# A change to a kernel

A Trainium2 kernel in Tile. Each change is traced through the code before it is run; then its result is given, and at the end why.

## The inputs

From the reference program:

~~~python
D_MODEL = 2048
BATCH = 1
SEQ = 256
DEPTH = 2
CHUNK = 64
Q_BLOCK = 128
HEAD_DIM = 128
N_HEADS = D_MODEL // HEAD_DIM
SB_HEADS = N_HEADS // 2
DIFF_HEADS = N_HEADS - SB_HEADS
SB_DIM = HEAD_DIM
DIFF_QK_DIM = HEAD_DIM // 2
DIFF_V_DIM = HEAD_DIM
ROT_DIM = DIFF_QK_DIM // 4
ROPE_THETA = 500000.0
SB_WIDTH = SB_HEADS * SB_DIM
DIFF_QK_WIDTH = DIFF_HEADS * 2 * DIFF_QK_DIM
DIFF_V_WIDTH = DIFF_HEADS * DIFF_V_DIM
MIX_WIDTH = SB_WIDTH + DIFF_V_WIDTH
IN_WIDTH = 3 * SB_WIDTH + 2 * DIFF_QK_WIDTH + DIFF_V_WIDTH
D_FF = (-(-8 * D_MODEL // 3) + 255) // 256 * 256
EPS = 1e-6
kernel_name = "stickbreak_diffattn_hybrid_encoder"
_drawn_inputs = setup_inputs
def setup_inputs(seed: int = 0) -> dict:
    key = jax.random.key(seed)
    ks = jax.random.split(key, 16)
    f32 = jnp.float32
    def nrm(k, shape, fan_in):
        return jax.random.normal(k, shape, f32) * (fan_in ** -0.5)
    def gain(k, shape):
        return 1.0 + 0.02 * jax.random.normal(k, shape, f32)
    return {
        "x": jax.random.normal(ks[0], (BATCH, SEQ, D_MODEL), f32),
        "w_in": nrm(ks[1], (DEPTH, D_MODEL, IN_WIDTH), D_MODEL),
        "w_o": nrm(ks[2], (DEPTH, MIX_WIDTH, D_MODEL), MIX_WIDTH),
        "sb_out_norm": gain(ks[3], (DEPTH, SB_HEADS, SB_DIM)),
        "diff_subln": gain(ks[4], (DEPTH, DIFF_HEADS, DIFF_V_DIM)),
        "lambda_q1": 0.1 * jax.random.normal(ks[5], (DEPTH, DIFF_QK_DIM), f32),
        "lambda_k1": 0.1 * jax.random.normal(ks[6], (DEPTH, DIFF_QK_DIM), f32),
        "lambda_q2": 0.1 * jax.random.normal(ks[7], (DEPTH, DIFF_QK_DIM), f32),
        "lambda_k2": 0.1 * jax.random.normal(ks[8], (DEPTH, DIFF_QK_DIM), f32),
        "pre_mix_norm": gain(ks[9], (DEPTH, D_MODEL)),
        "post_mix_norm": gain(ks[10], (DEPTH, D_MODEL)),
        "pre_ffn_norm": gain(ks[11], (DEPTH, D_MODEL)),
        "post_ffn_norm": gain(ks[12], (DEPTH, D_MODEL)),
        "w_gate": nrm(ks[13], (DEPTH, D_MODEL, D_FF), D_MODEL),
        "w_up": nrm(ks[14], (DEPTH, D_MODEL, D_FF), D_MODEL),
        "w_down": nrm(ks[15], (DEPTH, D_FF, D_MODEL), D_FF),
    }
def setup_inputs(seed=0):
    import zlib
    import numpy as np
    out = dict(_drawn_inputs(seed))
    spreads = {}
    factors = {'sb_out_norm': 3.381, 'diff_subln': 4.005, 'post_ffn_norm': 3.664}
    for name, (base, spread) in spreads.items():
        noise = np.random.default_rng([zlib.crc32(name.encode()), seed]).standard_normal(out[name].shape)
        drawn = base * np.exp(spread * noise) if base else spread * noise
        out[name] = __import__('jax').numpy.asarray(drawn.astype(out[name].dtype))
    for name, factor in factors.items():
        out[name] = (out[name] * factor).astype(out[name].dtype)
    return out
~~~

## The kernel

This version passes the check below. Parts that the changes do not touch are left out, as marked.

~~~python
import math
from contextlib import ExitStack, nullcontext
import concourse.bass as bass
import concourse.tile as tile
from concourse import mybir
from concourse._compat import with_exitstack
from concourse.masks import make_identity
F32 = mybir.dt.float32
F32R = mybir.dt.float32r
BF16 = mybir.dt.bfloat16
AF = mybir.ActivationFunctionType
ALU = mybir.AluOpType
AX = mybir.AxisListType
PSUM = bass.MemoryType.PSUM
P = 128
D = 2048
S = 256
L = 2
NT = S // P
KT = D // P
NH = 8
FF = 5632
CW = 512
EPS = 1e-6
NEG = -1e30
LOOKAHEAD = 4
PACE = 2
DEFER_ACT = 7
URGENT = 50
# ... lines 30 to 38 stand in the diff
FORMS_AT = {(2, 1): 2, (2, 3): 3}
SEVEN = (2, 4, 5, 6)
FIRST_SEVEN = (6,)
FIRST_ORDER = (0, 1, 3, 2, 7, 4, 6, 5)
NEXT_SEVEN = (5, 6)
MORE_SEVEN = (2, 3, 4, 5, 6)
HELPED_ONCE = (2, FF // CW - 1)
# ... lines 46 to 69 left out
def weight_order():
    order = []
    def queue(*blocks):
        order.append(blocks)
        return len(order) - 1
    def queue_pair(name, l, kp, c):
        return queue((name, l, 2 * kp, c), (name, l, 2 * kp + 1, c))
    roles = {}
    def queue_phase(key, name, l, kps, cc):
        for some in in_twos(kps):
            roles[queue(*((name, l, 2 * kp + 1, cc[1]) for kp in some))] = "u1", key, some
            for kp in some:
                roles[queue(*((name, l, 2 * kp, c) for c in cc))] = "first", key, (kp,)
        for some in in_twos(kps):
# ... lines 84 to 90 stand in the diff
            if n:
                queue_phase(("in", l, n), "w_in", l, IN_SEVENS[n], (ca, cb))
            for kp in IN_PLAIN[n]:
# ... lines 94 to 106 stand in the diff
                lay["up"][c, kp] = queue_pair("w_up", l, kp, c)
                if kp in gate_sevens(c):
                    sevens.add(lay["up"][c, kp])
        for half in range(2):
            cc = (2 * half, 2 * half + 1)
            order_d = [(c, kp) for kp in range(FF // P // 2) for c in cc]
            if half == 1 and l + 1 < L:
                order_d[-len(DOWN_LATE) :] = DOWN_LATE
            for c, kp in order_d:
                lay["down"][c, kp] = queue_pair("w_down", l, kp, c)
# ... lines 117 to 123 stand in the diff
    out = np.zeros((len(order), P, 2 * CW), np.float32)
    for i, (o, blocks) in enumerate(zip(out, order)):
        by_block = o.reshape(P, 2, CW).transpose(1, 0, 2)
        for j, (name, l, k, c) in enumerate(blocks):
            by_block[j] = inputs[name][l, k * P : (k + 1) * P, c * CW : (c + 1) * CW]
    return out
class Rooms:
    PASSING = ("a", "ah", "al", "w", "ra", "rb")
    SUMS = ("sh", "sl")
# ... lines 133 to 145 left out
    def tile(self, *args, **kw):
        for tags, pool in ((self.PASSING, self.passing), (self.SUMS, self.sums), (self.LATE, self.late)):
            if kw["tag"] in tags:
                return pool.tile(*args, **kw)
        return self.lasting.tile(*args, **kw)
# ... lines 151 to 169 left out
):
    nc = tc.nc
    const = ctx.enter_context(tc.tile_pool(name="const", bufs=1))
    small = ctx.enter_context(tc.tile_pool(name="small", bufs=4))
    wpool = ctx.enter_context(tc.tile_pool(name="wpool", bufs=1))
    ps = ctx.enter_context(tc.tile_pool(name="ps", bufs=1, space=PSUM))
    def acc_bank(name):
        return ps.tile([P, CW], F32, tag="acc", bufs=4, name=name)
    def bank(name):
        return ps.tile([P, CW], F32, tag="b", bufs=3, name=name)
    def last_bank(name):
        return ps.tile([P, CW], F32, tag="o", bufs=1, name=name)
# ... lines 182 to 188 stand in the diff
        for c in range(1, FF // CW):
            for n in (1, 2)[: 1 if c in HELPED_ONCE else 2]:
                helped[lay["gate"][c, gate_order(c)[n]]] = n == 1
    newest_seven = [None]
    jobs = []
    jobs_to = []
    for i in range(len(order)):
        role, _, kps = roles.get(i, (None, None, None))
        parts = 1 + len(kps[1]) if role == "last g1" else {"u1": 0, "first": 2}.get(role, 1)
        jobs += [(i, n) for n in range(parts)]
        jobs_to.append(len(jobs))
    ready = {}
    blocks, kept_u1 = {}, {}
    raws, loads = [], []
    fed = [0]
    def fetch(upto):
        while len(raws) < min(upto, len(stream)):
            i = len(raws)
            for j in range(i, min(i + EARLY + 1, mix_raw[3])):
                if j in sevens and j not in sums:
                    summed(j)
            if i in sevens:
                raws.append(sums[i])
                continue
            if i + 1 in sevens:
                g = mix_raw[0].tile([P, 2, CW], F32, tag="G", bufs=mix_raw[1], name=f"G{i}")
                with not_ahead(i):
                    loads.append(nc.sync.dma_start(g, stream[i]))
                raws.append(g)
                continue
            role, key, kps = roles.get(i, (None, None, None))
# ... lines 220 to 241 stand in the diff
    def summed(i):
        sums[i] = mix_raw[0].tile([P, 2, CW], F32, tag="T", bufs=mix_raw[2], name=f"T{i}")
        with not_ahead(i):
            loads.append(nc.sync.dma_start(sums[i], stream[i]))
        nc.gpsimd.dma_start(sums[i][:, 0, :], stream[i - 1][:, 0, :], accum_op=ALU.add)
    mix_pool = [None]
    mix_raw = [None, 0, 0, 0]
    def mixed_weights(i):
# ... lines 250 to 271 stand in the diff
        t2 = u[:, 1, :]
        nc.vector.tensor_tensor(out=t2, in0=t2, in1=u[:, 0, :], op=ALU.subtract)
        nc.vector.tensor_tensor(out=g, in0=g, in1=t2.unsqueeze(1).to_broadcast([P, 2, CW]), op=ALU.add)
        split(th2, tl2, t2)
        split(th[:, 0:2, :], tl[:, 0:2, :], g)
        t2 = th2, tl2
        return {"b22": b22, "t1": t1, "t2": t2, "t3": t3, "t4": t4}
    def split_tile(nm):
        hi = wpool.tile([P, 2, CW], F32R, tag="hi", bufs=6, name=f"hi{nm}")
        return hi, wpool.tile([P, 2, CW], F32R, tag="lo", bufs=6, name=f"lo{nm}")
    def rest_of(lo, src, hi):
        with behind():
            rests.append(nc.vector.tensor_tensor(out=lo, in0=src, in1=hi.bitcast(F32), op=ALU.subtract))
    def first_part(i, n, key, kp):
        raw, u1 = raws[i], kept_u1[key, kp]
        mine = blocks.setdefault((key, kp), {})
        hi, lo = split_tile(f"{i}_{n}")
        if n == 0:
            nc.vector.tensor_tensor(out=raw[:, 1, :], in0=raw[:, 0, :], in1=raw[:, 1, :], op=ALU.add)
            nc.scalar.activation(hi, raw, AF.Copy)
            nc.vector.tensor_tensor(out=u1[:, 1, :], in0=u1[:, 0, :], in1=raw[:, 1, :], op=ALU.subtract)
            rest_of(lo, raw, hi)
            names = "g0", "t1"
        else:
            nc.vector.tensor_tensor(out=raw[:, 1, :], in0=raw[:, 0, :], in1=u1[:, 1, :], op=ALU.add)
            for j, src in enumerate((u1[:, 1, :], raw[:, 1, :])):
# ... lines 298 to 300 left out
        for j, name in enumerate(names):
            mine[name] = hi[:, j, :], lo[:, j, :]
    def second_part(i, n, key, kps, every):
        raw = raws[i]
        hi, lo = split_tile(f"{i}_{n}")
        if n == 0:
            for j, kp in enumerate(kps):
                t2 = kept_u1[key, kp][:, 1, :]
                nc.vector.tensor_tensor(out=t2, in0=raw[:, j, :], in1=t2, op=ALU.add)
            src, hi, lo = (part[:, 0 : len(kps), :] for part in (raw, hi, lo))
            names = [(kp, "g1") for kp in kps]
        else:
            src = kept_u1[key, every[n - 1]]
# ... lines 314 to 316 left out
        for j, (kp, name) in enumerate(names):
            blocks[key, kp][name] = hi[:, j, :], lo[:, j, :]
    def feed(upto):
        fetch(upto)
        feed_jobs(jobs_to[min(upto, len(stream)) - 1])
    def feed_jobs(upto):
        while fed[0] < min(upto, len(jobs)):
            i, n = jobs[fed[0]]
            fetch(i + 1)
            raw = raws[i]
            fed[0] += 1
            if i in roles:
                role, key, kps = roles[i]
                if role == "first":
                    first_part(i, n, key, kps[0])
# ... lines 332 to 338 stand in the diff
            nc.scalar.activation(hi, raw, AF.Copy)
            ready[i] = (hi, lo)
            if i in helped:
                rest = nc.gpsimd.tensor_tensor(out=lo, in0=raw, in1=hi.bitcast(F32), op=ALU.subtract)
                if helped[i]:
                    tc.add_manual_dep(rest.ins, newest_seven[0].ins.name, AFTER, reason="the shared port")
                continue
            rest_of(lo, raw, hi)
    def rounded_next():
        i = jobs[fed[0]][0]
        fetch(i + 1)
        raw = raws[i]
        hi = wpool.tile([P, 2, CW], F32R, tag="hi", bufs=6, name=f"hi{i}")
        nc.scalar.activation(hi, raw, AF.Copy)
        lo = wpool.tile([P, 2, CW], F32R, tag="lo", bufs=6, name=f"lo{i}")
        ready[i] = (hi, lo)
        fed[0] += 1
        def rest(eng=nc.vector):
            r = eng.tensor_tensor(out=lo, in0=raw, in1=hi.bitcast(F32), op=ALU.subtract)
            if eng is nc.vector:
                rests.append(r)
# ... lines 360 to 362 left out
    held = [None, 0]
    follows, newest_rest = {}, {}
    def in_row(i):
        return tc.issue_after(follows[i].ins) if i in follows else nullcontext()
    def behind():
        if held[1] == 0:
            return nullcontext()
        held[1] -= 1
        return tc.issue_after(held[0].ins)
    def after_rests():
        return tc.issue_after(rests[-1].ins)
    def in_turn():
        return tc.issue_after(loads[-1].ins)
    def weights(i, ahead):
        feed_jobs(jobs_to[i] + ahead)
        return ready[i]
# ... lines 379 to 384 left out
    kept = ctx.enter_context(tc.tile_pool(name="kept", bufs=1, space=bass.MemoryType.DRAM))
# ... lines 386 to 392 left out
    def put_away(nm, n):
        if n == 0:
            away.append(kept.tile([P, NT, D], F32, name=f"away_{nm}"))
# ... lines 396 to 399 left out
    def late_room(shape, name, dtype=F32):
        return rooms.tile(shape, dtype, tag="late", name=name)
    def early_room(shape, name, dtype=F32):
        return rooms.tile(shape, dtype, tag="early", name=name)
# ... lines 404 to 410 left out
    idle = wpool.tile([P, CW], BF16, tag="lo", bufs=6, name="idle")
# ... lines 412 to 494 left out
    def rest_of_x(pb, t, cg, g0, tiles, js=range(4)):
# ... lines 496 to 506 left out
    def transposed(t, g0, tiles, cols=range(4)):
# ... lines 508 to 512 left out
        return [x_pool[0].tile([P, 2, S], F32R, tag="xT", bufs=KT, name=f"{nm}_{k}") for k in range(KT)]
    def squares_of(t, pool, nm, part, hs, behind=None):
# ... lines 515 to 520 left out
    def inv_rms(t, pool, nm, parts=None, part=None):
        ss = small.tile([P, 1], F32, tag="ssx", name=f"ssx_{nm}_{t}")
        if part is None:
            part = part_sums(t, nm)
# ... lines 525 to 536 left out
    def banks_for(n, ticks, held=False):
# ... lines 538 to 558 left out
    def unit(accs, stat, i, kp, toks, first, last, ahead=LOOKAHEAD):
        hi, lo = weights(i, ahead)
        for kk in range(2):
            tick()
            k = 2 * kp + kk
            for t in toks:
                st = stat[k]
                sh, sl = st[:, 0, t * P : (t + 1) * P], st[:, 1, t * P : (t + 1) * P]
                a = accs[t]
                nc.tensor.matmul(a, sh, hi[:, kk, :], start=first and kk == 0, stop=False, skip_group_check=open_sums[0])
                nc.tensor.matmul(a, sh, lo[:, kk, :], start=False, stop=False, skip_group_check=open_sums[0])
                nc.tensor.matmul(a, sl, hi[:, kk, :], start=False, stop=last and kk == 1, skip_group_check=open_sums[0])
    def squared(pool, src, ssm, c, t, nm):
        junk = pool.tile([P, CW], F32, tag="t2", name=f"jm_{nm}_{t}_{c}")
        nc.scalar.activation(junk, src, AF.Square, accum_out=ssm[t][:, c : c + 1])
    def gained(src, mg, gpost, c, t):
        nc.vector.tensor_tensor(out=mg[t, c // 2][:, c % 2, :], in0=src, in1=gpost[:, c * CW : (c + 1) * CW], op=ALU.mult)
    def shared_added(acc, mg, c, t):
        m = mg[t, c // 2][:, c % 2, :]
        nc.vector.tensor_tensor(out=m, in0=acc, in1=m, op=ALU.add)
        return m
    def evac_sum(pool, acc, mg, ssm, gpost, c, t, nm, summed=False):
# ... lines 581 to 583 left out
    def root_of(ssm, t, nm):
        tot = small.tile([P, 6], F32, tag="tot", name=f"tot_{nm}_{t}")
        three, most, half, ms, u, r = (tot[:, j : j + 1] for j in range(6))
# ... lines 587 to 597 left out
    def rescaled(mg, t, c, r):
        sl = x_part(t, c * CW, CW)
        nc.vector.scalar_tensor_tensor(out=sl, in0=mg[t, c // 2][:, c % 2, :], scalar=r, in1=sl, op0=ALU.mult, op1=ALU.add)
    def rescale(mg, ssm, t, nm, then=None, newest=None):
# ... lines 602 to 611 left out
        for c in range(4):
            if halves and c == 0:
                continue
            if halves and c == 3:
                for a in (0, CW // 2):
                    sl = x_part(t, c * CW + a, CW // 2)
# ... lines 618 to 631 left out
    def norm_pair(pool, ob, mix, mixed, h0, gcol, nm):
# ... lines 633 to 639 left out
        on = pool.tile([P, 4, P], F32, tag="t2", name=f"on_{nm}")
# ... lines 641 to 650 left out
        if nm[0] == "d":
            both = early_room([P, 2, 2, S], f"mix_{nm}", F32R)
        for j in range(2):
            mix[h0 + j] = both[:, j] if nm[0] == "d" else pool.tile([P, 2, S], F32R, tag="mixs", bufs=NH, name=f"mix_{nm}_{j}")
# ... lines 655 to 670 left out
    def attend(pool, kind, l, g, st, mix, mixed):
        for hp in range(2):
# ... lines 673 to 688 left out
            g0 = (64 if kind == "sb" else 80) + l * NH + h0
            yield from norm_pair(pool, ob, mix, mixed, h0 + (0 if kind == "sb" else NH), g0, nm)
    def stick_weights(pool, l, g, st):
        q, k = st["q"], st["k"]
        for hp in range(2):
# ... lines 694 to 720 left out
            ah = pool.tile([P, 2 * (S + P)], F32R, tag="ah", bufs=1, name=f"ah_{nm}")
            nc.scalar.activation(ah, a, AF.Copy)
            al = pool.tile([P, 2 * (S + P)], F32R, tag="al", bufs=1, name=f"al_{nm}")
# ... lines 724 to 818 left out
    def opening(pool, accs, xT, stats, sums_of, settle):
        xr = []
        def load():
            kp = len(xr)
            xr.append(pool.tile([P, 2, S], F32, tag="tok", name=f"xr{kp}"))
# ... lines 824 to 835 left out
        xr.append(pool.tile([P, 2, S], F32, tag="tok", name="xr0"))
# ... lines 837 to 839 left out
        both = []
        for i in range(2):
            both.append((
                wpool.tile([P, 2, CW], F32, tag="raw", bufs=4, name=f"raw{i}"),
                wpool.tile([P, 2, CW], F32R, tag="hi", bufs=6, name=f"hi{i}"),
                wpool.tile([P, 2, CW], F32R, tag="lo", bufs=6, name=f"lo{i}"),
# ... lines 846 to 861 left out
        for kp in range(KT // 2):
# ... lines 863 to 876 left out
    def first_stats(pool, rs):
        parts = []
        for t in range(NT):
            for h in range(0, 4, 2):
                both = early_room([P, 2, CW], f"x0_{t}_{h}")
# ... lines 882 to 893 left out
    def eight_in(accs, xT, l, cc, kp, toks, first, last, ahead=LOOKAHEAD):
# ... lines 895 to 902 left out
    def pair_forms(pool, spool, bufs, tiles, kp, nm, **kw):
        f = pool.tile([P, 2, S], F32, tag="t2", name=f"f{nm}_{kp}")
        for kk in range(2):
            st = tiles[2 * kp + kk]
            nc.vector.tensor_tensor(out=f[:, kk, :], in0=st[:, 0, :].bitcast(F32), in1=st[:, 1, :].bitcast(F32), op=ALU.add)
        return token_sums(pool, spool, bufs, f[:, 0, 0:P], f[:, 1, 0:P], f[:, 0, P:S], f[:, 1, P:S], f"{nm}_{kp}", **kw)
    def mixer_in(pool, l, rs, xT, mix, mixed, began):
        heads = {}
        forms, forms_o = {}, {}
        mix_pool[0] = pool.sums
        def sums_of(kp):
            forms[kp] = pair_forms(pool, pool.sums, len(IN_SEVENS[-1]), xT, kp, f"in{l}")
        for n, cc in enumerate(PAIRS):
            banks = began[0] if n == 0 and began else four_banks(n == 0, [f"in{l}_{c}_{t}" for t in range(NT) for c in cc])
            alone = n == len(PAIRS) - 1
            toks = {}
            def settle(t):
                with tc.high_priority(offset=URGENT):
                    for col, c in enumerate(cc):
# ... lines 922 to 924 left out
                        if kind in (2, 5):
                            if t == 0:
                                st["half"] = pool.tile([P, NT, CW], F32, tag="v", bufs=2, name=f"v{l}_{c}")
                            nc.scalar.activation(st["half"][:, t, :], src, AF.Copy, scale=rs[t][:, 0:1])
                            if t == 1:
                                st["v"] = st["half"]
                            continue
# ... lines 932 to 937 left out
            def flip(c, toks):
# ... lines 939 to 943 left out
                key = "q" if kind in (0, 3) else "k"
                tT = st[key] = pool.tile([P, 4, S], F32, tag="qk", bufs=4, name=f"{key}T{l}_{c}")
                for t in range(NT):
# ... lines 947 to 951 left out
                    nc.scalar.copy(tT[:, :, t * P : (t + 1) * P], pb.rearrange("p (h q) -> p h q", h=4))
                    yield 2
                st[key + "done"] = True
                if "qdone" in st and "kdone" in st:
                    if kind < 3:
                        start(stick_weights(pool, l, g, st))
                        start(attend(pool, "sb", l, g, st, mix, mixed))
                    else:
                        start(diff_weights(pool, l, g, st, ((range(4), 0),)))
                        start(diff_weights(pool, l, g, st, ((range(2), 1), (range(2, 4), 1))), 4)
                        start(attend(pool, "df", l, g, st, mix, mixed))
            if n == 0 and l == 0:
                opening(pool, banks, xT, first_stats(pool, rs), sums_of, settle)
# ... lines 965 to 971 stand in the diff
                    phased(banks, forms, xT, ("in", l, n), IN_SEVENS[n], [w[:, i, :] for i in range(3)])
                for j, kp in enumerate(kps):
                    last = j == len(kps) - 1
                    if n == 0 and 2 <= j < 4:
                        sums_of(j - 2)
                    if (n, j) in FORMS_AT:
                        sums_of(FORMS_AT[n, j])
                    if n == 0 and 3 <= j < 7:
                        put_away(f"in{l}", j - 3)
                    if n == 0 and j < 3:
                        continue
                    if n == 0 and j == 3:
                        for t in range(NT):
                            squares_of(t, pool, f"in{l}", began[1][t], (2, 3), began[2])
                        rs += [inv_rms(t, pool, f"in{l}", part=began[1][t]) for t in range(NT)]
                        scales(rs)
                    if last:
                        for t in range(NT):
                            eight_in(banks, xT, l, cc, kp, (t,), False, last)
                            settle(t)
                    else:
                        eight_in(banks, xT, l, cc, kp, range(NT), False, last)
                    if ahead and heads[0, 1].keys() >= {"qdone", "kdone"}:
                        kp = ahead.pop(0)
                        forms_o[kp] = pair_forms(pool, pool, 4, mix, kp, f"o{l}", tags=("tok", "tok"))
                for kp in ahead:
                    run_until(lambda: mixed >= {2 * kp, 2 * kp + 1})
                    forms_o[kp] = pair_forms(pool, pool, 4, mix, kp, f"o{l}", tags=("tok", "tok"))
# ... lines 1000 to 1005 left out
    def phased(banks, sums, tiles, key, kps, w):
        x11, x12, x21, x22 = banks
        job = next(n for n, (i, _) in enumerate(jobs) if roles.get(i, (0, 0))[:2] == ("first", key))
        def products(kp, *names):
            feed_jobs(job + 6 + next(n for n, left in enumerate(unread) if left))
            a11, a12, a22 = pair_blocks(tiles, kp)
            s1, s2, s3, s4 = sums[kp]
            todo = {
                "g0": (x11, a11), "t1": (x12, s1), "t2": (x22, s2), "t3": (x21, s3),
                "g1": (x11, a12), "b22": (x12, s4), "t4": (x21, a22),
            }
            for name in names:
# ... lines 1018 to 1021 left out
                product(bank, stat, blocks[key, kp][name], name not in begun, False)
                begun.add(name)
# ... lines 1024 to 1027 left out
        for kp in kps:
# ... lines 1029 to 1031 left out
        for some in in_twos(kps):
            tile_of.update({(kp, "g1"): len(unread) for kp in some})
            unread.append(len(some))
        for kp in kps:
            tile_of.update({(kp, name): len(unread) for name in ("b22", "t4")})
            unread.append(2)
        unread.append(1)
        def both(*names):
# ... lines 1040 to 1042 left out
        for two in in_twos(kps[:-2]):
            for names in (("g0", "t1"), ("t2", "t3")):
                for kp in two:
                    products(kp, *names)
        p1, p7, v1 = w
        both("g0")
        with tc.high_priority(offset=URGENT):
            nc.scalar.copy(p1, x11)
        both("t2")
        with tc.high_priority(offset=URGENT):
            nc.vector.tensor_tensor(out=v1, in0=x22, in1=p1, op=ALU.subtract)
        both("t3")
        with tc.high_priority(offset=URGENT):
            nc.scalar.copy(p7, x21)
            nc.vector.tensor_tensor(out=x21, in0=x21, in1=v1, op=ALU.subtract)
        both("t1")
        with tc.high_priority(offset=URGENT):
            nc.vector.tensor_tensor(out=x12, in0=x12, in1=v1, op=ALU.add)
            nc.vector.tensor_tensor(out=x22, in0=x12, in1=p7, op=ALU.subtract)
        for kp in kps:
# ... lines 1063 to 1067 left out
    def pair_blocks(tiles, kp):
        e, o = tiles[2 * kp], tiles[2 * kp + 1]
        return (e[:, 0, 0:P], e[:, 1, 0:P]), (o[:, 0, 0:P], o[:, 1, 0:P]), (o[:, 0, P:S], o[:, 1, P:S])
    def load_gain(pool, v, nm, gp=None):
        if gp is None:
            gp = pool.tile([P, D], F32, tag="gpost", bufs=1, name=f"gpost_{nm}")
# ... lines 1074 to 1077 left out
    def product(a, stat, moving, first, last):
        sh, sl = stat
        hi, lo = moving
        nc.tensor.matmul(a, sh, hi, start=first, stop=False, skip_group_check=open_sums[0])
        nc.tensor.matmul(a, sh, lo, start=False, stop=False, skip_group_check=open_sums[0])
        return nc.tensor.matmul(a, sl, hi, start=False, stop=last, skip_group_check=open_sums[0])
    def token_sums(pool, spool, bufs, a11, a12, a21, a22, nm, tags=("sh", "sl")):
        s = pool.tile([P, 4, P], F32, tag="t2", name=f"s{nm}")
        nc.vector.tensor_tensor(out=s[:, 0, :], in0=a21, in1=a22, op=ALU.add)
        nc.vector.tensor_tensor(out=s[:, 1, :], in0=s[:, 0, :], in1=a11, op=ALU.subtract)
        nc.vector.tensor_tensor(out=s[:, 2, :], in0=a21, in1=a11, op=ALU.subtract)
        nc.vector.tensor_tensor(out=s[:, 3, :], in0=a12, in1=s[:, 1, :], op=ALU.subtract)
        if spool is None:
# ... lines 1091 to 1098 stand in the diff
    def seven_products(banks, extra, sums, a11, a12, a22, hi, lo, m, first, last):
        s1, s2, s3, s4 = sums
        p1, p6, p7, q5 = extra
        todo = (
            (p1, a11, (hi[:, 0, :], lo[:, 0, :]), first, last),
            (banks[0], a12, (hi[:, 1, :], lo[:, 1, :]), False, False),
            (q5, s1, m["t1"], first, last),
            (banks[1], s4, m["b22"], False, False),
            (p6, s2, m["t2"], first, last),
            (p7, s3, m["t3"], first, last),
            (banks[2], a22, m["t4"], False, False),
        )
        for n, job in enumerate(todo):
            if n % 2 == 0:
                tick()
            newest_seven[0] = product(*job)
    def shared_part(extra, w):
        p1, p6, p7, q5 = extra
        nc.scalar.copy(w[0], p1)
        nc.vector.tensor_tensor(out=w[1], in0=p6, in1=w[0], op=ALU.subtract)
        nc.vector.tensor_tensor(out=w[2], in0=p7, in1=w[1], op=ALU.subtract)
        nc.vector.tensor_tensor(out=w[1], in0=q5, in1=w[1], op=ALU.add)
        return nc.vector.tensor_tensor(out=w[3], in0=q5, in1=w[2], op=ALU.subtract)
    def lo_last(banks, tiles, ws, kp, toks, first, last, kks=range(2)):
        for kk in kks:
            st = tiles[2 * kp + kk]
            for t in toks:
                tick()
                stat = (st[:, 0, t * P : (t + 1) * P], st[:, 1, t * P : (t + 1) * P])
                two = banks[2 * t : 2 * t + 2]
                for part, j, n in ((1, 0, 0), (0, 0, 1), (0, 1, 2)):
                    for a, w in zip(two, ws):
                        nc.tensor.matmul(a, stat[part], w[j][:, kk, :], start=first and kk + n == 0, stop=last and kk == 1 and n == 2)
    def passage(pool, accs, extra, mg, ssm, gpost, nm, g0, xT, idx, late_unit, names, eight):
        def last_units(t, some):
# ... lines 1134 to 1159 stand in the diff
            rests_next = [rounded_next()]
            gain(3, 0)
            r = [next(root)]
            rescaled(mg, 0, 0, r[0])
            last_units(1, (2,))
            pb = [turned_x(0, 0)]
            last_units(1, (3, 4, 5))
            rests_next.append(rounded_next())
            rests_next.pop(0)()
            rounded_x(pb[0], 0, 0, g0, xT)
            rests_next.pop(0)()
            rest_of_x(pb[0], 0, 0, g0, xT)
            rests_next.append(rounded_next())
            squared(pool, accs[2, 1], ssm, 2, 1, nm)
            rests_next.pop(0)()
            rests_next.append(rounded_next())
            rests_next.pop(0)()
            fetch(jobs[fed[0]][0] + 4)
            banks = four_banks(1, names)
            eight(banks, 0, (0,), True, False, range(2), 0)
            eight(banks, 1, (0,), False, False, (0,), 0)
            squared(pool, accs[3, 1], ssm, 3, 1, nm)
            root = root_of(ssm, 1, nm)
# ... lines 1183 to 1185 left out
            r.append(next(root))
            rescaled(mg, 1, 0, r[1])
            pb.append(turned_x(1, 0))
            eight(banks, 1, (0,), False, False, (1,), 0)
            gain(3, 1)
            rescaled(mg, 0, 1, r[0])
            rounded_x(pb[1], 1, 0, g0, xT)
            rest_of_x(pb[1], 1, 0, g0, xT)
            rests_next.append(rounded_next())
            eight(banks, 0, (1,), True, False, (0,), 0)
            pb.append(turned_x(0, 1))
            eight(banks, 0, (1,), True, False, (1,), 0)
            rounded_x(pb[2], 0, 1, g0, xT)
            rescaled(mg, 1, 1, r[1])
            rests_next.pop(0)()
            rests_next.append(rounded_next())
            rest_of_x(pb[2], 0, 1, g0, xT)
            pb.append(turned_x(1, 1))
            eight(banks, 1, (1,), False, False, range(2), 0)
            rests_next.pop(0)()
            turned_last = rounded_x(pb[3], 1, 1, g0, xT)
            newest = rest_of_x(pb[3], 1, 1, g0, xT)
        return r, banks, turned_last, newest
    began = None
    xT = None
    for l in range(L):
        pool = Rooms(tc, f"att{l}")
        if l == 0:
            xT = x_tiles("xT0")
        rs = []
        mix, mixed = {}, set()
        forms = mixer_in(pool, l, rs, xT, mix, mixed, began)
        nm = f"o{l}"
        mg = {}
        ssm = [small.tile([P, 4], F32, tag="ssm", name=f"ssm_o{l}_{t}") for t in range(NT)]
        got = four_banks(False, [f"o{l}_{c}_{t}" for t in range(NT) for c in (0, 1)])
        accs = {(c, t): got[2 * t + c] for c in (0, 1) for t in range(NT)}
# ... lines 1223 to 1229 stand in the diff
                forms[kp] = pair_forms(pool, pool.sums, len(IN_SEVENS[-1]), mix, kp, f"o{l}")
# ... lines 1231 to 1237 stand in the diff
                    for t, h in ((0, 0), (0, 1), (1, 0), (1, 1)):
                        load_x(t, h, away[-1] if l else None)
# ... lines 1240 to 1262 stand in the diff
        new_x_pool(f"xF{l}")
        xT = x_tiles(f"xF{l}")
        def late_unit(n, t):
            c, kp = late[n]
            unit({t: accs[c, t]}, mix, idx - 2 + n, kp, (t,), False, kp == LAST_O[-1], 0)
        def eight(banks, c, kp, toks, first, last, kks=range(2), ahead=LOOKAHEAD):
            ws = [weights(plan[l][name][c, kp], ahead) for name in ("gate", "up")]
            lo_last(banks, xT, ws, kp, toks, first, last, kks)
        for t in range(NT):
# ... lines 1272 to 1278 stand in the diff
            rounded_x(pb, t, cg, g0, xT)
            rest_of_x(pb, t, cg, g0, xT)
        third, fourth = gate_order(0)[2:4]
        eight(first_banks, 0, third, range(NT), False, False)
        part = [part_sums(t, f"ffn{l}") for t in range(NT)]
        for t in range(NT):
            squares_of(t, pool, f"ffn{l}", part[t], (0, 1), turned_last)
        for cg in (3, 2):
            for t in range(NT):
                with tc.issue_after(newest.ins):
                    rescaled(mg, t, cg, r[t])
                columns(turned_x(t, cg), t, cg)
        eight(first_banks, 0, fourth, range(NT), False, False, ahead=2)
# ... lines 1292 to 1295 left out
        mix_pool[0] = gu
        for tag, bufs, shape in (
            ("sh", len(SEVEN), [P, 4, P]),
            ("Th", 2, [P, 3, CW]),
            ("sl", len(SEVEN), [P, 4, P]),
            ("G", 3, [P, 2, CW]),
            ("T", 4, [P, 2, CW]),
        ):
            gu.tile(shape, F32, tag=tag, bufs=bufs, name=f"place_{tag}{l}")
        mix_raw[:] = gu, 3, 4, plan[l]["down"][0, 0]
        act = []
        forms = {}
        results = {}
        LAST = FF // CW - 1
        def act_room(c):
# ... lines 1311 to 1314 left out
            return late_room([P, 4, S], f"act{l}_{c}")
        def turned(c):
            for t in range(NT):
# ... lines 1318 to 1320 left out
                nc.scalar.copy(act[c][:, :, t * P : (t + 1) * P], pb.rearrange("p (k q) -> p k q", k=4))
            yield
        def pair_sums(kp):
            f = pool.tile([P, 2, S], F32, tag="t2", name=f"f{l}_{kp}")
            for kk in range(2):
                st = xT[2 * kp + kk]
                nc.vector.tensor_tensor(out=f[:, kk, :], in0=st[:, 0, :].bitcast(F32), in1=st[:, 1, :].bitcast(F32), op=ALU.add)
            forms[kp] = token_sums(pool, gu if kp in SEVEN else None, len(SEVEN), f[:, 0, 0:P], f[:, 1, 0:P], f[:, 0, P:S], f[:, 1, P:S], f"{l}_{kp}")
        def seven(banks, extra, c, kp, first, last):
            hi, lo = weights(plan[l]["gate"][c, kp], LOOKAHEAD)
            m = weights(plan[l]["up"][c, kp], LOOKAHEAD)
            e, o = xT[2 * kp], xT[2 * kp + 1]
            a11, a12, a22 = (e[:, 0, 0:P], e[:, 1, 0:P]), (o[:, 0, 0:P], o[:, 1, 0:P]), (o[:, 0, P:S], o[:, 1, P:S])
            seven_products(banks, extra, forms[kp], a11, a12, a22, hi, lo, m, first, last)
        for c in range(FF // CW):
            banks = four_banks(1 - c % 2, [f"c{q}_{l}_{c}" for q in ("11", "12", "21", "22")]) if c else first_banks
            mine = gate_sevens(c)
            order = gate_order(c)[0 if c else 4 :]
            extra = None
            for n, kp in enumerate(order, 0 if c else 2):
# ... lines 1341 to 1354 left out
                if kp == mine[0]:
                    extra = four_banks(c % 2, [f"{q}_{l}_{c}" for q in ("p1", "p6", "p7", "q5")])
# ... lines 1357 to 1387 left out
        mix_pool[0] = new_x_pool(f"sums{l}")
        dn = tc.alloc_tile_pool(name=f"dn{l}", bufs=4, reuse_waits="tile")
        mix_raw[:] = dn, 3, 3, plan[l]["down"][3, FF // P // 2 - 1] + 1
        exp_ln_tables()
        gpost = load_gain(dn, post_ffn_norm[l], f"ffn{l}")
        mg = {}
        ssm = [small.tile([P, 4], F32, tag="ssm", name=f"ssm_d{l}_{t}") for t in range(NT)]
        nkp = FF // P // 2
        for half in range(2):
            split, forms = {}, {}
# ... lines 1398 to 1411 left out
            got = four_banks(half, [f"dn{l}_{c}_{t}" for t in range(NT) for c in cc])
            accs = {(c, t): got[2 * t + c % 2] for c in cc for t in range(NT)}
            def down(kp, toks):
# ... lines 1415 to 1418 left out
                for kk in range(2):
# ... lines 1420 to 1422 left out
                    for t in toks:
                        sh, sl = jh[:, kk, t * P : (t + 1) * P], jl[:, kk, t * P : (t + 1) * P]
# ... lines 1425 to 1440 left out
            for kp in range(nkp - tail):
# ... lines 1442 to 1451 left out
                if kp == mine[0]:
                    extra = four_banks(1 - half, [f"{q}_d{l}_{half}" for q in ("p1", "p6", "p7", "q5")])
                down_seven(kp)
                if kp == mine[-1]:
                    for t in range(NT):
                        mg[t, half] = dn.tile([P, 2, CW], F32, tag="qk", bufs=4, name=f"mg_d{l}_{t}_{half}")
# ... lines 1458 to 1464 left out
            if half == 1:
                xT = None
            if by_hand:
                new_x_pool(f"x{l + 1}")
                xT = x_tiles(f"xI{l}")
                g0 = (l + 1) * KT
                def late_unit(n, t):
# ... lines 1472 to 1486 left out
                part = [part_sums(t, f"in{l + 1}") for t in range(NT)]
# ... lines 1488 to 1497 left out
            for t in range(NT):
# ... lines 1499 to 1502 left out
                for c in cc:
                    for kp in range(nkp - tail, nkp):
# ... lines 1505 to 1508 left out
                        for kk in range(2):
                            sh, sl = jh[:, kk, t * P : (t + 1) * P], jl[:, kk, t * P : (t + 1) * P]
# ... lines 1511 to 1526 left out
_OUTS = [((1, 256, 2048), "float32")]
# ... lines 1528 to 1538 left out
def kernel(**inputs):
# ... lines 1540 to 1549 left out
    for name, a in feeds:
        arrays[f"in_{name}_dram"] = a
        args.append(nc.dram_tensor(f"in_{name}_dram", a.shape, _mybir.dt.from_np(a.dtype), kind="ExternalInput").ap())
    for i, (shape, dtype) in enumerate(_OUTS):
        dt = _mybir.dt.from_np(_np.dtype(dtype))
        args.append(nc.dram_tensor(f"out_{i}_dram", shape, dt, kind="ExternalOutput").ap())
# ... lines 1556 to 1558 left out
    got = tuple(r.results[0][f"out_{i}_dram"] for i in range(len(_OUTS)))
    return got[0]
~~~

## The check

Each version is built for the chip and then run in the instruction-level simulator with its race detector on. The run must end, and the outputs must be finite and agree with the reference within bounds. A version can fail by a data race, a semaphore race, a deadlock, NaN or inf, wrong values, a read of memory that it has not written, or a refusal by the build. The simulator fills memory that was never written with NaN and refuses most reads of bytes that still belong to an earlier tile. Tile gives a tile its slot at its first write; tiles of one tag take their slots in the order in which the code first writes them, while other ready work may be reordered; a deadlock over slots is found when the kernel is built.

## Change 1, to the kernel above

~~~diff
--- before.py
+++ after.py
@@ -30,9 +30,9 @@
 TAIL = 3
 KP_O = (4, 5, 6, 7, 0, 2, 1, 3)
 O_PHASED, O_PLAIN = KP_O[:3], KP_O[3:]
-LATE_O = (6, 4, 0, 1, 5, 2)
+O_LATER = (4, 5, 6)
+LATE_O = (0, 1, 2)
 LAST_O = (3, 7)
-O_SEVEN = (4, 5)
 PAIRS = ((6, 8), (10, 7), (9, 0), (11, 2), (1, 3), (4, 5))
 IN_SEVENS = ((), (0, 1), (0, 1), (0, 1, 2, 3), (0, 1, 2), (0, 1, 2, 3))
 IN_PLAIN = tuple(tuple(kp for kp in range(8) if kp not in mine) for mine in IN_SEVENS)
@@ -84,7 +84,7 @@
             roles[queue(*((name, l, 2 * kp + 1, cc[0]) for kp in some))] = "g1", key, some
         roles[len(order) - 1] = "last g1", key, (some, kps)
     plan = []
-    sevens, own = set(), set()
+    sevens = set()
     for l in range(L):
         lay = {"in": {}, "o": {}, "gate": {}, "up": {}, "down": {}}
         for n, (ca, cb) in enumerate(PAIRS):
@@ -94,13 +94,12 @@
                 lay["in"][ca, kp] = queue_pair("w_in", l, kp, ca)
                 lay["in"][cb, kp] = queue_pair("w_in", l, kp, cb)
         queue_phase(("o", l), "w_o", l, O_PHASED, (0, 1))
-        order_o = [(c, kp) for kp in O_PLAIN for c in (0, 1)]
-        order_o += [(c, kp) for kp in LATE_O for c in (2, 3)] + [(c, kp) for c in (2, 3) for kp in LAST_O]
-        lay["order_o"] = order_o
-        for c, kp in order_o:
+        for kp in O_PLAIN:
+            for c in (0, 1):
+                lay["o"][c, kp] = queue_pair("w_o", l, kp, c)
+        queue_phase(("o2", l), "w_o", l, O_LATER, (2, 3))
+        for c, kp in [(c, kp) for kp in LATE_O for c in (2, 3)] + [(c, kp) for c in (2, 3) for kp in LAST_O]:
             lay["o"][c, kp] = queue_pair("w_o", l, kp, c)
-            if c == 3 and kp in O_SEVEN:
-                own.add(lay["o"][c, kp])
         for c in range(FF // CW):
             for kp in gate_order(c):
                 lay["gate"][c, kp] = queue_pair("w_gate", l, kp, c)
@@ -117,7 +116,7 @@
                 if c % 2 and kp in DOWN_SEVEN[half]:
                     sevens.add(lay["down"][c, kp])
         plan.append(lay)
-    return order, plan, sevens, own, roles
+    return order, plan, sevens, roles
 def weights_laid_out(inputs):
     import numpy as np
     order, *_ = weight_order()
@@ -182,7 +181,7 @@
     def four_banks(odd, names):
         makers = (bank, bank, bank, last_bank) if odd else (acc_bank,) * 4
         return [make(n) for make, n in zip(makers, names)]
-    order, plan, sevens, own, roles = weight_order()
+    order, plan, sevens, roles = weight_order()
     stream = [weights_in_turn[i].rearrange("p (k n) -> p k n", k=2) for i in range(len(order))]
     helped = {}
     for lay in plan:
@@ -220,22 +219,23 @@
             if role == "u1":
                 raws.append(None)
                 for j, kp in enumerate(kps):
-                    kept_u1[key, kp] = late_room([P, 2, CW], f"u1_{i}_{j}")
+                    kept_u1[key, kp] = upper_room(key, f"u1_{i}_{j}")
                     with not_ahead(i):
                         loads.append(nc.sync.dma_start(kept_u1[key, kp][:, 0, :], stream[i][:, j, :]))
                 continue
-            if i in own or i + 1 in own:
-                raw = mix_pool[0].tile([P, 2, CW], F32, tag="v", bufs=2, name=f"V{i}")
-            else:
-                raw = wpool.tile([P, 2, CW], F32, tag="raw", bufs=4, name=f"raw{i}")
-            mixing = bool({i, i + 1} & own)
+            raw = wpool.tile([P, 2, CW], F32, tag="raw", bufs=4, name=f"raw{i}")
             raws.append(raw)
             some = slice(0, {"g1": len, "last g1": lambda both: len(both[0])}.get(role, lambda _: 2)(kps))
-            with not_ahead(i) if mixing else nullcontext():
-                loads.append(nc.sync.dma_start(raw[:, some, :], stream[i][:, some, :]))
-            if not mixing:
-                usual.append((i, loads[-1]))
+            loads.append(nc.sync.dma_start(raw[:, some, :], stream[i][:, some, :]))
+            usual.append((i, loads[-1]))
     usual = []
+    def upper_room(key, name):
+        if key[0] != "o2":
+            return late_room([P, 2, CW], name)
+        tag, bufs = ("v", 2) if uppers[0] < 2 else ("qk", 4)
+        uppers[0] += 1
+        return mix_pool[0].tile([P, 2, CW], F32, tag=tag, bufs=bufs, name=name)
+    uppers = [0]
     def not_ahead(i):
         return tc.issue_after(next(load.ins for j, load in reversed(usual) if j <= i - LEAD))
     sums = {}
@@ -250,22 +250,13 @@
         g, u = raws[i - 1], raws[i]
         hi = wpool.tile([P, 2, CW], F32R, tag="hi", bufs=6, name=f"hi{i}")
         lo = wpool.tile([P, 2, CW], F32R, tag="lo", bufs=6, name=f"lo{i}")
-        if i in own:
-            th = wpool.tile([P, 2, CW], F32R, tag="hi", bufs=6, name=f"Th{i}")
-            tl = wpool.tile([P, 2, CW], F32R, tag="lo", bufs=6, name=f"Tl{i}")
-            th2 = mix_pool[0].tile([P, 2 * (S + P)], F32R, tag="ah", bufs=1, name=f"T2h{i}")[:, 0:CW]
-            tl2 = mix_pool[0].tile([P, 2 * (S + P)], F32R, tag="al", bufs=1, name=f"T2l{i}")[:, 0:CW]
-        else:
-            th = mix_pool[0].tile([P, 3, CW], F32R, tag="Th", bufs=2, name=f"Th{i}")
-            tl = mix_pool[0].tile([P, 3, CW], F32R, tag="Tl", bufs=2, name=f"Tl{i}")
-            th2, tl2 = th[:, 2, :], tl[:, 2, :]
+        th = mix_pool[0].tile([P, 3, CW], F32R, tag="Th", bufs=2, name=f"Th{i}")
+        tl = mix_pool[0].tile([P, 3, CW], F32R, tag="Tl", bufs=2, name=f"Tl{i}")
+        th2, tl2 = th[:, 2, :], tl[:, 2, :]
         def split(h, l, w):
             nc.scalar.activation(h, w, AF.Copy)
             with in_row(i):
                 newest_rest[i] = nc.vector.tensor_tensor(out=l, in0=w, in1=h.bitcast(F32), op=ALU.subtract)
-        if i in own:
-            with after_rests():
-                nc.vector.tensor_tensor(out=u[:, 0, :], in0=g[:, 0, :], in1=u[:, 0, :], op=ALU.add)
         split(hi, lo, u)
         t1, b22 = ((hi[:, k, :], lo[:, k, :]) for k in range(2))
         t3, t4 = ((th[:, k, :], tl[:, k, :]) for k in range(2))
@@ -332,7 +323,7 @@
                 else:
                     second_part(i, n, key, *((kps, ()) if role == "g1" else kps))
                 continue
-            if i in sevens or i in own:
+            if i in sevens:
                 ready[i] = mixed_weights(i)
                 continue
             hi, lo = split_tile(i)
@@ -965,7 +956,7 @@
                 start(lambdas())
             else:
                 kps = IN_PLAIN[n]
-                ahead = list(O_SEVEN) if alone else []
+                ahead = list(O_PHASED[:2]) if alone else []
                 if n:
                     open_sums[0] = True
                     w = pool.tile([P, 4, CW], F32, tag="gpost", bufs=1, name=f"w{l}_{n}")
@@ -1091,8 +1082,9 @@
             both = late_room([P, 2, 4, P], f"ss{nm}", F32R)
             sh, sl = both[:, 0], both[:, 1]
         else:
-            sh = spool.tile([P, 4, P], F32R, tag=tags[0], bufs=bufs, name=f"sh{nm}")
-            sl = spool.tile([P, 4, P], F32R, tag=tags[1], bufs=bufs, name=f"sl{nm}")
+            shape = [P, 2 * (S + P)] if tags[0] == "ah" else [P, CW]
+            both = [spool.tile(shape, F32R, tag=tag, bufs=bufs, name=f"{h}{nm}") for tag, h in zip(tags, ("sh", "sl"))]
+            sh, sl = (part[:, 0:CW].rearrange("p (j c) -> p j c", j=4) for part in both)
         nc.scalar.activation(sh, s, AF.Copy)
         nc.vector.tensor_tensor(out=sl, in0=s, in1=sh.bitcast(F32), op=ALU.subtract)
         return [(sh[:, j, :], sl[:, j, :]) for j in range(4)]
@@ -1134,26 +1126,30 @@
             for n in some:
                 late_unit(n, t)
         def gain(c, t):
-            gained(mg[t, 1][:, c - 2, :] if t == 0 else accs[c, 1], mg, gpost, c, t)
+            gained(mg[t, 1][:, c - 2, :] if t == 0 and extra else accs[c, t], mg, gpost, c, t)
+        def whole(c):
+            return shared_added(accs[c, 0], mg, c, 0) if extra else accs[c, 0]
         m = [mg[t, 1][:, h, :] for t in range(NT) for h in range(2)]
-        p1, p6, p7, q5 = extra
+        p1, p6, p7, q5 = extra or [None] * 4
         by_hand = {mybir.EngineType.Activation, mybir.EngineType.DVE, mybir.EngineType.PE}
         with tc.manual_schedule(engines=by_hand):
             last_units(0, (0, 1))
-            nc.scalar.copy(m[0], p1)
-            nc.vector.tensor_tensor(out=m[1], in0=p6, in1=m[0], op=ALU.subtract)
-            nc.vector.tensor_tensor(out=m[2], in0=p7, in1=m[1], op=ALU.subtract)
+            if extra:
+                nc.scalar.copy(m[0], p1)
+                nc.vector.tensor_tensor(out=m[1], in0=p6, in1=m[0], op=ALU.subtract)
+                nc.vector.tensor_tensor(out=m[2], in0=p7, in1=m[1], op=ALU.subtract)
             feed(idx + 4)
-            nc.vector.tensor_tensor(out=m[1], in0=q5, in1=m[1], op=ALU.add)
-            nc.vector.tensor_tensor(out=m[3], in0=q5, in1=m[2], op=ALU.subtract)
-            for c in (2, 3):
-                nc.vector.tensor_tensor(out=accs[c, 1], in0=accs[c, 1], in1=m[c], op=ALU.add)
+            if extra:
+                nc.vector.tensor_tensor(out=m[1], in0=q5, in1=m[1], op=ALU.add)
+                nc.vector.tensor_tensor(out=m[3], in0=q5, in1=m[2], op=ALU.subtract)
+                for c in (2, 3):
+                    nc.vector.tensor_tensor(out=accs[c, 1], in0=accs[c, 1], in1=m[c], op=ALU.add)
             last_units(0, (2, 3))
-            squared(pool, shared_added(accs[2, 0], mg, 2, 0), ssm, 2, 0, nm)
+            squared(pool, whole(2), ssm, 2, 0, nm)
             gain(2, 0)
             last_units(0, (4, 5))
             last_units(1, (0, 1))
-            squared(pool, shared_added(accs[3, 0], mg, 3, 0), ssm, 3, 0, nm)
+            squared(pool, whole(3), ssm, 3, 0, nm)
             root = root_of(ssm, 0, nm)
             next(root)
             next(root)
@@ -1223,7 +1219,6 @@
         for t in range(NT):
             mg[t, 0] = pool.tile([P, 2, CW], F32, tag="qk", bufs=4, name=f"mg_o{l}_{t}_0")
         w = [mg[0, 0][:, 0, :], mg[0, 0][:, 1, :], mg[1, 0][:, 0, :]]
-        units = plan[l]["order_o"]
         run_until(lambda: mixed >= {2 * kp + j for kp in O_PHASED for j in range(2)})
         for kp in O_PHASED:
             if kp not in forms:
@@ -1231,7 +1226,7 @@
         phased(got, forms, mix, ("o", l), O_PHASED, w)
         pool.end_of_sums()
         mix_pool[0] = pool
-        for n, (c, kp) in enumerate(units[: 2 * len(O_PLAIN)]):
+        for n, (c, kp) in enumerate([(c, kp) for kp in O_PLAIN for c in (0, 1)]):
             if n == 1:
                 xs[:] = [[late_room([P, D // 2], f"x{l}_{t}_{h}") for h in range(2)] for t in range(NT)]
                 with in_turn():
@@ -1240,23 +1235,22 @@
                 gpost = load_gain(pool, post_mix_norm[l], f"mix{l}")
             run_until(lambda: mixed >= {2 * kp, 2 * kp + 1})
             unit({t: accs[c, t] for t in range(NT)}, mix, plan[l]["o"][c, kp], kp, range(NT), False, kp == KP_O[-1])
+            if (c, kp) == (1, KP_O[-2]):
+                for later in O_LATER[2:]:
+                    forms[later] = pair_forms(pool, pool, 1, mix, later, f"later{l}", tags=("ah", "al"))
             if kp == KP_O[-1]:
                 for t in range(NT):
                     squared(pool, accs[c, t], ssm, c, t, nm)
                     gained(accs[c, t], mg, gpost, c, t)
         got = four_banks(True, [f"o{l}_{c}_{t}" for t in range(NT) for c in (2, 3)])
         accs = {(c, t): got[2 * t + c - 2] for c in (2, 3) for t in range(NT)}
+        w = [pool.tile([P, 2 * (S + P)], F32, tag="a", bufs=2, name=f"w{j}_o{l}")[:, 0:CW] for j in range(2)]
+        w.append(pool.tile([P, 2 * (S + P)], F32, tag="w", bufs=3, name=f"w2_o{l}")[:, 0:CW])
+        uppers[0] = 0
+        phased(got, forms, mix, ("o2", l), O_LATER, w)
         for kp in LATE_O[:-1]:
-            i, j = (plan[l]["o"][c, kp] for c in (2, 3))
-            if kp not in O_SEVEN:
-                for c, i in ((2, i), (3, j)):
-                    unit({t: accs[c, t] for t in range(NT)}, mix, i, kp, range(NT), kp == LATE_O[0], False)
-                continue
-            if kp == O_SEVEN[0]:
-                extra = four_banks(False, [f"{q}_o{l}" for q in ("p1", "p6", "p7", "q5")])
-            hi, lo = weights(i, LOOKAHEAD)
-            m = weights(j, LOOKAHEAD)
-            seven_products(got, extra, forms[kp], *pair_blocks(mix, kp), hi, lo, m, kp == O_SEVEN[0], kp == O_SEVEN[-1])
+            for c in (2, 3):
+                unit({t: accs[c, t] for t in range(NT)}, mix, plan[l]["o"][c, kp], kp, range(NT), False, False)
         g0 = 32 + l * KT
         idx = plan[l]["o"][2, LAST_O[0]]
         late = [(c, LATE_O[-1]) for c in (2, 3)] + [(c, kp) for c in (2, 3) for kp in LAST_O]
@@ -1272,7 +1266,7 @@
             mg[t, 1] = pool.tile([P, 2, CW], F32, tag="qk", bufs=4, name=f"mg_o{l}_{t}_1")
         names = [f"c{q}_{l}_0" for q in ("11", "12", "21", "22")]
         r, first_banks, turned_last, newest = passage(
-            pool, accs, extra, mg, ssm, gpost, nm, g0, xT, idx, late_unit, names,
+            pool, accs, None, mg, ssm, gpost, nm, g0, xT, idx, late_unit, names,
             lambda banks, n, *args: eight(banks, 0, gate_order(0)[n], *args),
         )
         def columns(pb, t, cg):
~~~

### Trace

1. The hunks, in diff order.
   - Constants: `O_SEVEN` goes. `O_LATER = (4, 5, 6)` arrives, and `LATE_O` becomes `(0, 1, 2)`.
   - `weight_order`: `own` goes. The w_o stream becomes phase ("o"), ten plain pairs, phase ("o2") on columns 2,3, then late pairs.
   - `fetch`: the raw "V" tiles go. `upper_room` and the counter `uppers` place the o2 u1 tiles in tags "v" (2) and "qk" (4).
   - `mixed_weights` and `feed_jobs`: the `own` branches go.
   - `mixer_in`: `ahead = list(O_PHASED[:2])`.
   - `token_sums`: flat tiles, optionally [P, 768] for "ah"/"al".
   - `passage`: `extra` may be None.
   - Main body: the kp 6 forms are recomputed in "ah"/"al", scratch `w` comes from tags "a"/"w", then `uppers[0] = 0`, `phased(... "o2" ...)`, plain late units, and a passage without extras.

2. Column coverage. For columns 2,3 the phase has kp 4,5,6, `LATE_O` has 0,1,2 and `LAST_O` has 3,7. That is all eight once. `plan[l]["o"]` receives columns 2,3 for 0,1,2,3,7 only, and every remaining reader (the `LATE_O[:-1]` loop, `late`, `idx`) asks only for those. `late` still has six entries, with kp 2 first, and `idx - 2 + n` matches the queue order (2,2),(3,2),(2,3),(2,7),(3,3),(3,7). Indices agree.

3. Banks. `got = four_banks(True, ...)` gives (2,t0),(3,t0),(2,t1),(3,t1), and `phased` unpacks `x11, x12, x21, x22 = banks`, the layout of the first phase. Later units have `first` False, so nothing clears the sums. VectorE rewrites x21, x12 and x22 in place between matmuls. The Trainium skill's PSUM page says such writes leave the has_written bits alone, and t3, t1 and t2 have set them on those columns, so later matmuls add. The starting flags rest on `begun`, whose first value lies in left-out lines 1024 to 1027.

4. Passage without extras. `p1, p6, p7, q5 = extra or [None] * 4` unpacks. Both uses of these names are under `if extra`. `whole(c)` returns `accs[c, 0]`, and `gain(c, 0)` reads `accs[c, 0]`, which late units for t 0 have finished when `gain(2, 0)` is reached: entries 0 to 3 of `late` end column 2. `mg[0, 1]` is then written by `gained` before `rescaled` reads it. No name is read unwritten.

5. Forms. kp 4,5 come from `mixer_in` in "tok". kp 6 is first built in `pool.sums`, which `end_of_sums` closes, then rebuilt after unit (1, 1) in "ah"/"al", before `phased` for o2. `[P, 2 * (S + P)]` is 768 wide and `[:, 0:CW]` takes 512, rearranged to 4 by 128. Written before read. The scratch w tiles are SBUF F32, written by ScalarE and VectorE, and legal.

6. Slots of u1, part one. Is every o2 u1 tile given the tag intended? A u1 entry has zero jobs, and `fetch` is called as `fetch(i + 1)` for the entry of the job being fed. The o2 entries start as u1(4,5), first 4, first 5, u1(6), first 6, if `in_twos` cuts from the front. Its body is left out; the lambda `len(both[0])` on "last g1" indicates that the last group may be the short one, which fits that cut. With a cut from the back that length would always be two for these phases.

7. Part two, the counter by hand, layer 0. Number the jobs from the first plain o pair as 0, so plain jobs are 0 to 9. "first" has 2 parts: kp 4 is jobs 10, 11, kp 5 is 12, 13, kp 6 is 14, 15. Each unit calls `feed_jobs(jobs_to[i] + ahead)` with ahead 4.
   - Unit 0 feeds below 5.
   - Unit 5 feeds below 10.
   - Unit 6 feeds below 11: job 10 makes `fetch` pass u1(4,5), and `uppers[0]` goes 0 to 2. Both tiles take "v".
   - Unit 9, the last, feeds below 14: jobs 10 to 13, so `fetch` stops at first 5.

   `phased` for the earlier "o" fed at most a few jobs past its own end: 11 jobs in that phase, 6 ahead of about 11 unread entries, so about 6 plain ones and no o2 entry.

8. Part three, the reset. Now `uppers[0] = 0` runs, then `phased(... "o2" ...)`. Its first `feed_jobs(job + 6 + 0)` reaches jobs 14, 15 and so fetches u1(6). The test `("v", 2) if uppers[0] < 2 else ("qk", 4)` sees 0, not 2. The third u1 tile takes "v", while u1(4) and u1(5) hold the two "v" slots.

9. Can a "v" slot free itself first? The last readers of u1(4) are in `second_part`: for n 0, `t2 = kept_u1[key, kp][:, 1, :]`, and for n at least 1, `src = kept_u1[key, every[n - 1]]`, in the "last g1" jobs. Those jobs come after first 6 in `jobs`, and their `hi`/`lo` tiles share the tags with first 6's, so they are first written after them. first 6 n 1 needs `u1[:, 1, :]`, computed from `u1[:, 0, :]`, which is the load that waits for the slot. The n 0 hi copy of first 6 can go ahead, but the n 1 hi tile cannot, and every later hi tile follows it. So u1(6) waits for u1(4)'s release, and that release waits for u1(6). Reordering cannot help, because the tag order is fixed.

10. Would the other cut escape? With (4),(5,6), job 12 is fed by unit 8 and fetches u1(5,6) before the reset, giving v, v, qk. Then no cycle forms, and the later "qk" users (two `mg` with t,0, one u1, two `mg` with t,1) fit, since u1 is done before the last `mg` is written. The outcome hinges on `in_twos`, and step 6 favours the front cut.

11. Weighing. The other new accesses closed. The strongest fault is the reset of `uppers` between the lookahead fetch of two u1 tiles and the fetch of the third, which puts three long-lived tiles on two "v" slots, on every schedule. The forecast is a slot deadlock found when the kernel is built. The remaining doubt is the unprinted grouping.

Verdict before the run: it deadlocks (chance of passing: 27 in 100).

### Result

The version deadlocked.

~~~text
DeadlockException: Deadlock detected!
Tile u1_117_0_3503 (needed by I-3504, InstDMACopy from kernel.py::224) is waiting for a slot of tag 'v' of pool 'att0_lasting' (bufs=2); all of that tag's slots are held by u1_114_0_3379, u1_114_1_3381.
Tile raw122_3601 (needed by I-3602, InstDMACopy from kernel.py::229) is waiting for a slot of tag 'raw' of pool 'wpool' (bufs=4); all of that tag's slots are held by raw118_3505, raw119_3526, raw120_3540, raw121_3589.
If the tiles on a line above must be live at the same time, raise bufs= for their tag or give some of them another tag.
  line 1550, in kernel: with _tile.TileContext(nc) as tc:
~~~

## Trying a fix

Steps 7 to 9 found this fault. `u1_114_0` and `u1_114_1` are u1(4) and u1(5), holding both 'v' slots of `att0_lasting`; `u1_117_0` is u1(6), sent to 'v' because `uppers[0] = 0` follows their fetch. The full 'raw' tag behind `raw122` is likely fallout.

~~~diff
--- before.py
+++ after.py
@@ -1227,4 +1227,5 @@
         pool.end_of_sums()
         mix_pool[0] = pool
+        uppers[0] = 0
         for n, (c, kp) in enumerate([(c, kp) for kp in O_PLAIN for c in (0, 1)]):
             if n == 1:
@@ -1247,5 +1248,4 @@
         w = [pool.tile([P, 2 * (S + P)], F32, tag="a", bufs=2, name=f"w{j}_o{l}")[:, 0:CW] for j in range(2)]
         w.append(pool.tile([P, 2 * (S + P)], F32, tag="w", bufs=3, name=f"w2_o{l}")[:, 0:CW])
-        uppers[0] = 0
         phased(got, forms, mix, ("o2", l), O_LATER, w)
         for kp in LATE_O[:-1]:
~~~

The counter now restarts in each layer before plain unit 6 fetches u1(4,5), so the tags come out v, v, qk. On 'qk', two `mg` tiles and u1(6) take three of four slots; the second later `mg` waits for u1(6), whose last reader precedes it. The risk is a fault the build stop hid: the scratch in "a" and "w", the "ah"/"al" forms, or a left-out user of 'qk' or 'tok'. The counts close, so a pass is more likely than not. Chance of passing: 72 in 100.

The patched version passed the check.

The pass confirms that u1 tiles tagged v, v, qk leave no cycle, and bears out the slot count on 'qk' in the forecast; the patched version was not run on a chip. The patch cures the fault: it moves one reset, adds no order and gives up no part of the change. The run tried both layers together, so it does not show what the reset does in each. Part of the cycle rests on left-out lines: 298 to 300 and 314 to 316, where the `hi` and `lo` tiles of these parts are filled. The message itself names the two holders of 'v' and the tile that waits. The patch leaves the 'raw' tag as it was and that wait is gone too, which bears out that it was fallout.

## Why change 1 failed

A slot is free only after its holder's last access, so tiles that live together need a slot each, and a counter that deals the tags must not restart between two fetches of such a group where that puts more of them on a tag than it has slots. A restart before the group's first fetch or after its last is safe for that group, if the earlier holders of its slots can be released without it. The rule comes from how Tile allots the slots of a tag. Before the change no counter existed: the w_o blocks in "v" were a pair of raw tiles that `mixed_weights` read out before the next pair needed the slots.

On a chip. The build stops while the instructions are being ordered, so no program exists and nothing reaches a chip.

The trace in hindsight. The forecast was right, and by the real cause. Steps 8 and 9 decided it, on the job count of step 7, which holds when recounted. Steps 6 and 10 rested on the left-out body of `in_twos`; the tile names in the message, two under one entry and one under a later entry, settle the cut as (4,5),(6). Step 3 left the starting flags to left-out lines; the patched version runs the same phase on those banks, so the simulator accepts them. The patched version also bears out step 5 on the "ah"/"al" forms and the scratch in "a" and "w". No second fault showed.

To carry over. When a tag is chosen by a counter at fetch time, find where the lookahead first and last fetches the entries of a group, and check that no reset of the counter falls between those fetches.
